# A change to a kernel

A Trainium2 kernel in Tile for eight cores. Each change is traced through the code before it is run; then its result is given, and at the end why.

## The inputs

From the reference program:

~~~python
D_MODEL = 2048
BATCH = 1
SEQ = 256
DEPTH = 1
HEAD_DIM = 128
ROPE_THETA = 10000.0
Q_BLOCK = 128
NEG_INF = -1e30
FOX_HEADS = 6
NSA_HEADS = 4
CMP_LEN = 32
CMP_STRIDE = 16
CMP_HIDDEN = 256
SLC_LEN = 64
SLC_TOPN = 16
WIN = 512
SLC_FORCE = 1e4
DSA_HEADS = 6
DSA_KV_RANK = 256
IDX_HEADS = 16
IDX_DIM = 64
IDX_TOPK_MAX = 256
D_FF = ((8 * D_MODEL + 3 * 256 - 1) // (3 * 256)) * 256
PLE_DIM = 256
ALPHA = (2 * DEPTH) ** 0.25
BETA = (8 * DEPTH) ** -0.25
IN_COLS = sum(w for _, w in SPLITS)
kernel_name = 'hybrid_fox_nsa_dsa_deepnorm'
_drawn_inputs = setup_float32
def setup_float32(seed: int = 0) -> dict:
    key = jax.random.key(0)
    ks = jax.random.split(key, 24)
    L, D = DEPTH, D_MODEL
    cw = CMP_LEN * HEAD_DIM
    def nrm(k, shape, s):
        return jax.random.normal(k, shape, jnp.float32) * s
    return {
        'x': nrm(ks[0], (BATCH, SEQ, D), 1.0),
        'p': nrm(ks[1], (DEPTH, BATCH, SEQ, PLE_DIM), 1.0),
        'w_in': nrm(ks[2], (L, D, IN_COLS), D ** -0.5),
        'fox_f_bias': 3.0 + nrm(ks[3], (L, FOX_HEADS), 0.5),
        'nsa_pe_k': nrm(ks[4], (L, CMP_LEN, HEAD_DIM), 0.1),
        'nsa_pe_v': nrm(ks[5], (L, CMP_LEN, HEAD_DIM), 0.1),
        'nsa_cmp_k1': nrm(ks[6], (L, cw, CMP_HIDDEN), cw ** -0.5),
        'nsa_cmp_k2': nrm(ks[7], (L, CMP_HIDDEN, HEAD_DIM), CMP_HIDDEN ** -0.5),
        'nsa_cmp_v1': nrm(ks[8], (L, cw, CMP_HIDDEN), cw ** -0.5),
        'nsa_cmp_v2': nrm(ks[9], (L, CMP_HIDDEN, HEAD_DIM), CMP_HIDDEN ** -0.5),
        'dsa_kv_norm': 1.0 + nrm(ks[10], (L, DSA_KV_RANK), 0.02),
        'dsa_kv_up': nrm(ks[11], (L, DSA_KV_RANK, 2 * HEAD_DIM), DSA_KV_RANK ** -0.5),
        'w_br_fox': nrm(ks[12], (L, FOX_HEADS * HEAD_DIM, D), (FOX_HEADS * HEAD_DIM) ** -0.5),
        'w_br_nsa': nrm(ks[13], (L, NSA_HEADS * HEAD_DIM, D), (NSA_HEADS * HEAD_DIM) ** -0.5),
        'w_br_dsa': nrm(ks[14], (L, DSA_HEADS * HEAD_DIM, D), (DSA_HEADS * HEAD_DIM) ** -0.5),
        'w_out': nrm(ks[15], (L, D, D), BETA * D ** -0.5),
        'ln1_g': 1.0 + nrm(ks[16], (L, D), 0.02),
        'ln1_b': nrm(ks[17], (L, D), 0.02),
        'w_ffn_in': nrm(ks[18], (L, D, 2 * D_FF), BETA * D ** -0.5),
        'w_ffn_out': nrm(ks[19], (L, D_FF, D), BETA * D_FF ** -0.5),
        'ln2_g': 1.0 + nrm(ks[20], (L, D), 0.02),
        'ln2_b': nrm(ks[21], (L, D), 0.02),
        'w_ple_in': nrm(ks[22], (L, PLE_DIM, D), BETA * PLE_DIM ** -0.5),
        'w_ple_gate': nrm(ks[23], (L, D, D), D ** -0.5),
    }
def setup_float32(seed=0):
    import zlib
    import numpy as np
    out = dict(_drawn_inputs(seed))
    spreads = {}
    factors = {'nsa_pe_k': 8.0,
     'nsa_pe_v': 7.818,
     'nsa_cmp_k1': 3.347,
     'nsa_cmp_k2': 3.238,
     'dsa_kv_norm': 8.0,
     'ln1_g': 8.341,
     'ln1_b': 8.123,
     'ln2_g': 8.657,
     'ln2_b': 8.327,
     'fox_f_bias': 3.867}
    for name, (base, spread) in spreads.items():
        noise = np.random.default_rng([zlib.crc32(name.encode()), seed]).standard_normal(out[name].shape)
        drawn = base * np.exp(spread * noise) if base else spread * noise
        out[name] = jnp.asarray(drawn.astype(out[name].dtype))
    for name, factor in factors.items():
        out[name] = (out[name] * factor).astype(out[name].dtype)
    return out
def setup_inputs():
    return {k: jnp.asarray(v).astype(jnp.bfloat16) for k, v in setup_float32(0).items()}
~~~

## The kernel

This version passes the check below. Parts that the changes do not touch are left out, as marked.

~~~python
import numpy as np
import ml_dtypes
import concourse.bass as bass
from concourse import mybir
BF = mybir.dt.bfloat16
F32 = mybir.dt.float32
I32 = mybir.dt.int32
ALU = mybir.AluOpType
ACT = mybir.ActivationFunctionType
AX = mybir.AxisListType
ALL8 = ("core_a", "core_b", "hbm")
NEG = -1e30
ALPHA = 2.0 ** 0.25
S = 256
D = 2048
FF = 704
def input_shard_spec():
    return {
        "nsa_cmp_k1": (None, None, ALL8),
        "nsa_cmp_v1": (None, None, ALL8),
        "w_br_fox": (None, None, ALL8),
        "w_br_nsa": (None, None, ALL8),
        "w_br_dsa": (None, None, ALL8),
        "w_out": (None, None, ALL8),
        "w_ffn_out": (None, ALL8, None),
        "w_ple_in": (None, None, ALL8),
        "w_ple_gate": (None, None, ALL8),
    }
def _rope(pos, dim):
    inv = (1.0 / (np.float32(10000.0) ** (np.arange(0, dim, 2, dtype=np.float32) / np.float32(dim)))).astype(np.float32)
    ang = np.asarray(pos, np.float32)[:, None] * inv[None, :]
    c = np.cos(ang).T
    s = np.sin(ang).T
    reps = 128 // dim
    cc = np.concatenate([c, c] * reps, 0)
    ss = np.concatenate([-s, s] * reps, 0)
    return cc.astype(np.float32), ss.astype(np.float32)
def _consts():
# ... lines 39 to 41 left out
    def put(name, a):
        nonlocal pos
        p, n = a.shape
        bf[:p, pos:pos + n] = a
        off[name] = (pos, n)
        pos += n
# ... lines 48 to 54 left out
    for i in range(2):
        L = np.zeros((128, 96), np.float32)
# ... lines 57 to 68 left out
    L = np.zeros((128, 128), np.float32)
# ... lines 70 to 73 left out
    L = np.zeros((128, 256), np.float32)
# ... lines 75 to 78 left out
    L = np.zeros((128, 32 + 16), np.float32)
# ... lines 80 to 105 left out
    for r in range(8):
# ... lines 107 to 109 left out
        cf[r, :, 128] = np.tile((qp >= 31).astype(np.float32), 4)
    return bf.astype(ml_dtypes.bfloat16), off, core.astype(ml_dtypes.bfloat16), f, cf, g.astype(ml_dtypes.bfloat16)
SLOTS = np.array([
# ... lines 113 to 121 left out
def kernel(tc, ins, outs):
# ... lines 123 to 133 left out
    V, A, T, G, SP = nc.vector, nc.scalar, nc.tensor, nc.gpsimd, nc.sync
    with tc.sbuf_pool(name="sb", bufs=1) as sb, tc.psum_pool(name="ps", bufs=8) as ps:
        def sbt(shape, dt, name, tag=None):
            return sb.tile(shape, dt, name=name, tag=tag or name)
        def pst(shape, dt, name):
            return ps.tile(shape, dt, name=name, tag="b")
# ... lines 140 to 163 left out
        def load(out, in_, depth=4, eng=None, after=None):
            i = (eng or SP).dma_start(out=out, in_=in_)
            if after is not None:
                tc.add_manual_dep(i.ins, after.ins.name, mybir.DependencyInfo(mybir.DependencyClass.Sync, mybir.DependencyReason.DATA), reason="load after send")
            if depth:
                if len(chain) >= depth:
                    tc.add_manual_dep(i.ins, chain[-depth].ins.name, mybir.DependencyInfo(mybir.DependencyClass.Sync, mybir.DependencyReason.DATA), reason="load throttle")
                chain.append(i)
            return i
# ... lines 173 to 198 left out
        ET = mybir.EngineType
        MS = tc.manual_schedule(engines={ET.PE, ET.DVE, ET.Activation, ET.SP, ET.Pool})
        with tc.collective(replica_groups=[list(range(8))], shared_outs=shared, sems=27) as cc, MS:
            sems = list(cc.sems)
            def bcast(sem, dst, src, repeat=None, rearrange=None):
                kw = dict(repeat=repeat) if repeat else dict(rearrange=rearrange)
                return cc.remote_dma_broadcast_einops(dst, src, remote_sem=sem, **kw)
            def C(name, p=128):
                o, n = off[name]
                return cbt[0:p, o:o + n]
            PERM64 = cfx[:, 0:128]
            DUP = cfx[:, 128:256]
            PDUP = cfx[:, 256:384]
            ISEL = cfx[:, 384:416]
# ... lines 213 to 217 left out
            def slot(j):
                return SP.value_load(d_slots[bass.ds(pid, 1), j:j + 1], min_val=0, max_val=11874 - 256)
# ... lines 220 to 244 left out
            G.memset(one6[:], 1.0)
            def warm(n):
                wup = pst([128, 256], F32, "wup")
                for _ in range(n):
                    T.matmul(wup[:], zero[:, 0:128], zero[:], start=True, stop=True)
            warm(6)
            for c in range(4):
                pp = pst([128, 4, 256], BF, "pp")
# ... lines 253 to 257 left out
                A.copy(xT[:, c * 4 + 2:c * 4 + 4, :], pp[:, 2:4])
                warm(3)
            def proj(w, m=128):
                zp = pst([m, 256], F32, "zp")
                for kt in range(16):
                    T.matmul(zp[:], w(kt), xT[:, kt, :], start=(kt == 0), stop=(kt == 15))
                return zp
            th = sbt([128, 3, 2, 2, 128], BF, "th")
            def gate(b, m):
                zp = proj(lambda kt: wg[b][:, kt, m * 128:(m + 1) * 128])
                for a in range(2):
                    A.activation(th[:, b, a, m, :].rearrange("p (r i) -> p r i", i=16), zp[:].rearrange("p (r a i) -> p r a i", a=2, i=16)[:, :, a, :], ACT.Tanh, scale=0.5)
            SC = 128.0 ** -0.5
            def topk():
                m8 = sbt([32, 8], F32, "m8")
                for _ in range(8):
                    V.max(m8[:], scw[:])
                    yield
                    V.match_replace(scw[:], m8[:], scw[:], -3.0e38)
                    yield
                V.tensor_scalar(scw[:], scw[:], -2.0e38, NEG, ALU.is_gt, ALU.mult)
                yield
                V.tensor_tensor(drhs[0:32, :], scw[:], ccbt[0:32, 0:256], ALU.add)
                yield
            tk_it = topk()
            def tk(n=1):
                for _ in range(n):
                    next(tk_it, None)
            def gates():
                for b, m in ((0, 0), (0, 1), (2, 0), (2, 1), (1, 0), (1, 1)):
                    zp = pst([128, 256], F32, "zg")
                    for kt in range(16):
                        T.matmul(zp[:], wg[b][:, kt, m * 128:(m + 1) * 128], xT[:, kt, :], start=(kt == 0), stop=(kt == 15))
                        if kt == 15:
                            for a in range(2):
                                A.activation(th[:, b, a, m, :].rearrange("p (r i) -> p r i", i=16), zp[:].rearrange("p (r a i) -> p r a i", a=2, i=16)[:, :, a, :], ACT.Tanh, scale=0.5)
                        yield
            gt_it = gates()
            def gt(n):
                for _ in range(n):
                    next(gt_it, None)
# ... lines 299 to 314 left out
            def load_wg(b):
                for h in range(4):
                    load(wg[b][:, 4 * h:4 * h + 4], win[:, 4 * h:4 * h + 4, bass.ds(5730 + b * 2048 + pid * 256, 256)])
            for h in range(2):
                load(wiq[:, 1, 8 * h:8 * h + 8], win[:, 8 * h:8 * h + 8, bass.ds(col[3], 128)])
            load_wg(0)
            for i, n in enumerate(("k", "v")):
                v = ins[f"nsa_cmp_{n}1"][0].rearrange("(l d) j -> d l j", d=128)
                for h in range(2):
                    load(w1[:, i, 16 * h:16 * h + 16], v[:, 16 * h:16 * h + 16])
            load(w2[0:32], ins["nsa_cmp_k2"][0].rearrange("(r p) d -> p r d", p=32), 0)
            load(w2[32:64], ins["nsa_cmp_v2"][0].rearrange("(r p) d -> p r d", p=32), 0)
            load_wg(2)
            load_wg(1)
            def late_small():
                for i, n in enumerate(["ln1_g", "ln1_b", "ln2_g", "ln2_b"]):
                    yield load(lnr[16 * i:16 * i + 16, :], ins[n][0].rearrange("(k p) -> k p", p=128), 0)
                yield load(xo[:], xv[:, :, bass.ds(pid * 256, 256)], 0)
                yield load(pt[:], ins["p"][0, 0].rearrange("(t p) c -> p t c", p=128), 0)
                yield load(wpi[:], ins["w_ple_in"][0].rearrange("(k p) c -> p k c", p=128), 0)
                for i, n in enumerate(["ln2_g", "ln2_b"]):
                    yield load(lgb[:, i, :], ins[n][:, bass.ds(pid * 256, 256)].broadcast_to([128, 256]), 0)
            smalls = late_small()
            zq = sbt([128, 2, 8, 32], BF, "zq")
            i_q = 0
            def qproj(j):
                zp = proj(lambda kt: wp1[:, kt, j * 128:(j + 1) * 128])
                A.activation(zq[:, j].rearrange("p s f -> p (s f)"), zp[:], ACT.Copy, scale=SC)
                return bcast(sems[2], q1[:, :, j, :], zq[:, j], rearrange="R p S f -> S p R f")
            i_q += qproj(0)
            i_q += qproj(1)
            fbf = sbt([6, 2], F32, "fbf")
            kvgf = sbt([128, 2], F32, "kvgf")
            kupg = sbt([128, 2, 256], BF, "kupg")
            dgf = sbt([128, 2, 128], F32, "dgf", tag="zik")
            onesF = sbt([128, 128], F32, "onesF")
            G.tensor_copy(kvgf[:], kvg[:])
            for k in range(2):
                G.tensor_scalar(kupg[:, k], kup[:, k], kvgf[:, k:k + 1], None, ALU.mult)
            G.tensor_copy(fbf[:, 0:1], fb[:])
            G.tensor_scalar(fbf[:, 1:2], fb[:], -1.0, None, ALU.mult)
            cc.wait_inc(sems[1], i_k, acquire=[e2])
            zp = proj(lambda kt: wiq[:, 0, kt, :])
            zs0 = sbt([128, 8, 32], F32, "zs0")
            V.tensor_copy(zs0[:].rearrange("p s f -> p (s f)"), zp[:])
            i_iq = bcast(sems[0], iq[:], zs0[:], rearrange="R p S f -> S p R f")
            o_, _ = off["perm64"]
            G.tensor_copy(cfx[:], cbt[:, o_:o_ + 432])
            scr = sbt([128, 2048], F32, "scr", tag="xtok")
            kt1 = sbt([128, 2, 2, 256], F32, "kt1", tag="wfi")
            kt0 = scr[:, 1024:1536].rearrange("p (a b) -> p a b", a=2)
            kdp = pst([128, 256], F32, "kdp")
            for k in range(2):
                T.matmul(kdp[:], kupg[:, k, 0:128], e2[:, 4, k, :], start=(k == 0), stop=(k == 1))
            kds = sbt([128, 256], BF, "kds")
            A.copy(kds[:], kdp[:])
            sq = sbt([128, 2, 256], BF, "sq")
            A.activation(sq[:], e2[:, 4], ACT.Square)
            fa = sbt([6, 2, 256], F32, "fa")
            zf = e2[0:6, 7, 0, :]
            A.activation(fa[:, 0], zf, ACT.Abs, bias=fbf[:, 0:1])
            A.activation(fa[:, 1], zf, ACT.Relu, scale=-1.0, bias=fbf[:, 1:2])
            A.activation(fa[:, 0], fa[:, 0], ACT.Exp, scale=-1.0)
            zkp = proj(lambda kt: wik[:, kt, :], 80)
            zik = sbt([80, 256], F32, "zikx", tag="one6")
            V.tensor_copy(zik[:], zkp[:])
            ziq = sbt([80, 32], F32, "ziq")
            V.tensor_copy(ziq[64:80, :], zik[64:80, bass.ds(vpid * 32, 32)])
            krp2 = pst([128, 2, 256], F32, "krp2")
            T.matmul(krp2[:], C("perm128"), e2[:, 5:7, 0, :], start=True, stop=True)
            krp = pst([128, 256], F32, "krp")
            T.matmul(krp[:], C("perm128"), kds[:], start=True, stop=True)
            gw = pst([128, 6], F32, "gw")
            for t in range(2):
                for k in range(2):
                    T.matmul(gw[:, 4 + t:5 + t], sq[:, k, t * 128:(t + 1) * 128], C("ones")[:, 0:1], start=(k == 0), stop=(k == 1))
            ikp = pst([128, 2, 256], F32, "ikp")
            T.matmul(ikp[:, 0, :], DUP[0:64], zik[0:64, :], start=True, stop=True)
            T.matmul(ikp[:, 1, :], PDUP[0:64], zik[0:64, :], start=True, stop=True)
            for hh in range(4):
                T.matmul(gw[32 * hh:32 * hh + 32, 0:4], ziq[64:80, :], cfx[64:80, 416 + 4 * hh:420 + 4 * hh], start=True, stop=True, tile_position=(64, 32 * hh))
            rr = sbt([128, 2, 2], F32, "rr2")
            A.activation(fa[:, 0], fa[:, 0], ACT.Ln, bias=1.0)
            A.activation(rr[:, 0], gw[:, 4:6], ACT.Ln, bias=eps6[:, 0:1], scale=1.0 / 256.0)
            A.activation(rr[:, 1], rr[:, 0], ACT.Exp, scale=-0.5)
            cc.wait_inc(sems[0], i_iq, acquire=[iq[:]])
            iqp = pst([128, 8, 32], F32, "iqp")
            T.matmul(iqp[:], PERM64, iq[:], start=True, stop=True)
            ikt = scr[:, 1536:2048].rearrange("p (a b) -> p a b", a=2)
            V.tensor_tensor(ikt[:, 0, :], ikp[:, 0, :], cft[:, 0:256], ALU.mult)
            V.tensor_tensor(ikt[:, 1, :], ikp[:, 1, :], cft[:, 256:512], ALU.mult)
            iqt = sbt([128, 2, 8, 32], F32, "iqt")
            V.tensor_tensor(iqt[:, 0], iq[:], ccft[:, 64:96].unsqueeze(1).broadcast_to([128, 8, 32]), ALU.mult)
            ikr = sbt([128, 256], F32, "ikr")
            V.tensor_tensor(ikr[:], ikt[:, 0, :], ikt[:, 1, :], ALU.add)
            V.tensor_tensor(iqt[:, 1], iqp[:], ccft[:, 96:128].unsqueeze(1).broadcast_to([128, 8, 32]), ALU.mult)
            gws = sbt([128, 4], F32, "gws")
            V.tensor_copy(gws[:], gw[:, 0:4])
            iqr = sbt([128, 8, 32], F32, "iqr")
            V.tensor_tensor(iqr[:], iqt[:, 0], iqt[:, 1], ALU.add)
            cc.wait_inc(sems[2], i_q, acquire=[q1[:]])
            qrp = pst([128, 10, 32], F32, "qrp")
# ... lines 417 to 441 left out
            for hf in range(2):
                lo = 64 * hf
                for u in range(2):
                    T.matmul(ips[hf][:, u, :], iqr[lo:lo + 64, 4 * u:4 * u + 4, :], ikr[lo:lo + 64, :], start=True, stop=True, tile_position=(lo, 0))
                A.activation(isc[:, 2 * hf:2 * hf + 2], ips[hf][:], ACT.Relu)
            zv = sbt([128, 2, 128], BF, "zv")
# ... lines 448 to 495 left out
            def smax(sc, P, n, name):
                nm = sbt([P, n], F32, name + "nm")
                V.tensor_reduce(nm[:], sc[:], AX.X, ALU.max, negate=True)
                return nm
            def sexp(sc, nm, P, n, name):
                pe_ = sbt([P, n, 256], BF, name + "p")
                sm = sbt([P, n], F32, name + "sm")
                for i in range(n):
                    A.activation(pe_[:, i, :], sc[:, i, :], ACT.Exp, bias=nm[:, i:i + 1], accum_out=sm[:, i:i + 1])
                return pe_, sm
            def snorm(pe_, sm, n):
                for i in range(n):
                    V.tensor_scalar(pe_[:, i, :], pe_[:, i, :], sm[:, i:i + 1], None, ALU.mult)
            def strans(pe_, P, n, name, ev):
                tp = pst([128, n, 2, P], BF, name + "tp")
                for i in range(n):
                    for kt in range(2):
                        T.transpose(tp[:, i, kt, :], pe_[:, i, kt * 128:(kt + 1) * 128], C("ident", P)[:, 0:P])
                pT = sbt([128, n, 2, P], BF, name + "pT")
                ev(pT[:], tp[:])
                return pT
            tk()
            nmF = smax(fs_, 96, 2, "fx")
            pF, smF = sexp(fs_, nmF, 96, 2, "fx")
            gt(4)
            ns_ = pst([128, 2, 256], F32, "nsc")
            for i in range(2):
# ... lines 523 to 526 left out
            pN, smN = sexp(ns_, nmN, 128, 2, "ns")
            gt(8)
            hp_ = pst([64, 15], F32, "hidp")
            for kv in range(2):
# ... lines 531 to 535 left out
            A.copy(hx[:, 0], hp_[:])
            gt(4)
            cc.wait_inc(sems[3], i_v, acquire=[v1[:]])
            gg = pst([128, 3], F32, "gg")
# ... lines 540 to 544 left out
            tk(2)
            V.reciprocal(smF[:], smF[:])
            tk()
            snorm(pF, smF, 2)
# ... lines 549 to 555 left out
            V.tensor_scalar(gsg[:], gsg[:], 0.5, 0.5, ALU.mult, ALU.add)
            V.reciprocal(smN[:], smN[:])
            tk()
            V.tensor_tensor(gsg[:, 0:1], gsg[:, 0:1], ccft[:, 128:129], ALU.mult)
# ... lines 560 to 565 left out
            tk(20)
            gt(8)
            pTf = strans(pF, 96, 2, "fx", A.copy)
            gt(6)
            oT = sbt([128, 16, 32], BF, "oT")
            of = pst([128, 6, 32], F32, "of")
# ... lines 572 to 576 left out
            i_f = bcast(sems[6], oF, oT[:, 0:6, :], repeat="R p h q -> S p R h q")
            gt(8)
            pTn = strans(pN, 128, 2, "ns", A.copy)
            gt(8)
            ds_ = pst([96, 2, 256], F32, "dsc")
            for i in range(2):
                T.matmul(ds_[:, i, :], C("rep3"), drhs[:], start=True, stop=False)
                T.matmul(ds_[:, i, :], qr[:, 3 * i:3 * i + 3, :], kdr[:], start=False, stop=True)
            nmD = smax(ds_, 96, 2, "ds")
            pD, smD = sexp(ds_, nmD, 96, 2, "ds")
            cc.wait_inc(sems[4], i_h, acquire=[hs[:]])
            gt(4)
            kcp = pst([128, 15], F32, "kcp")
            for r in range(8):
                T.matmul(kcp[:], w2[0:32, r, :], hs[0:32, r, :], start=(r == 0), stop=(r == 7))
            vcp = pst([15, 128], F32, "vcp")
            for r in range(8):
                T.matmul(vcp[:], hs[32:64, r, :], w2[32:64, r, :], start=(r == 0), stop=(r == 7), tile_position=(32, 0))
            kcs = sbt([128, 15], BF, "kcs")
            V.tensor_scalar(kcs[:], kcp[:], 0.5, None, ALU.mult)
            vc = sbt([15, 128], BF, "vc")
            A.activation(vc[:], vcp[:], ACT.Copy, scale=0.5)
            gt(4)
            kcr = pst([128, 15], F32, "kcr")
            T.matmul(kcr[:], C("perm128"), kcs[:], start=True, stop=True)
            kct = sbt([128, 2, 15], F32, "kct")
            V.tensor_tensor(kct[:, 0, :], kcs[:], cgt[:, 512:527], ALU.mult)
            V.tensor_tensor(kct[:, 1, :], kcr[:], cgt[:, 527:542], ALU.mult)
            kcc = sbt([128, 15], BF, "kcc")
            V.tensor_tensor(kcc[:], kct[:, 0, :], kct[:, 1, :], ALU.add)
            gt(4)
            csc = pst([128, 15], F32, "csc")
            T.matmul(csc[:], C("rep4"), ccbt[:, 256:271], start=True, stop=False)
            T.matmul(csc[:], qr[:, 6:10, :], kcc[:], start=False, stop=True)
            gt(2)
            cnm = sbt([128, 1], F32, "cnm")
            V.tensor_reduce(cnm[:], csc[:], AX.X, ALU.max, negate=True)
            cpe = sbt([128, 15], BF, "cpe")
            csm = sbt([128, 1], F32, "csm")
            cpe_ev = A.activation(cpe[:], csc[:], ACT.Exp, bias=cnm[:], accum_out=csm[:])
            V.reciprocal(smD[:], smD[:])
            snorm(pD, smD, 2)
            gt(4)
            pTd = strans(pD, 96, 2, "ds", V.tensor_copy)
            gt(3)
            od = pst([128, 2, 96], F32, "od")
            for i in range(2):
                for kt in range(2):
                    T.matmul(od[:, i, :], vd[:, kt, :], pTd[:, i, kt, :], start=(kt == 0), stop=(kt == 1))
            V.tensor_copy(oT[:, 10:16, :].rearrange("p h q -> p (h q)"), od[:].rearrange("p a b -> p (a b)"))
            i_d = bcast(sems[5], oD, oT[:, 10:16, :], repeat="R p h q -> S p R h q")
            V.reciprocal(csm[:], csm[:])
            V.tensor_scalar(cpe[:], cpe[:], csm[:], gsg[:, 0:1], ALU.mult, ALU.mult)
            ctp = pst([15, 128], BF, "ctp")
            T.transpose(ctp[:], cpe[:], C("ident"))
            cpT = sbt([15, 128], BF, "cpT")
            V.tensor_copy(cpT[:], ctp[:])
            gt(2)
            on = pst([128, 128], F32, "on")
            for i in range(2):
                for kt in range(2):
                    T.matmul(on[:], vsw[:, i, kt, :], pTn[:, i, kt, :], start=(i == 0 and kt == 0), stop=False)
            T.matmul(on[:], vc[:], cpT[:], start=False, stop=True)
            oN_ev = V.tensor_copy(oT[:, 6:10, :].rearrange("p h q -> p (h q)"), on[:])
            i_n = bcast(sems[7], oN, oT[:, 6:10, :], repeat="R p h q -> S p R h q")
            gt(96)
            wbr = sbt([128, 16, 256], BF, "wbr", tag="WB")
            for n, o, cnt in [("w_br_fox", 0, 6), ("w_br_dsa", 10, 6), ("w_br_nsa", 6, 4)]:
                v = ins[n][0].rearrange("(h p) c -> p h c", p=128)
                for h in range(0, cnt, cnt // 2):
                    load(wbr[:, o + h:o + h + cnt // 2], v[:, h:h + cnt // 2])
                    next(smalls, None)
            wo = sbt([128, 16, 256], BF, "wo", tag="WA")
            wov = ins["w_out"][0].rearrange("(k p) c -> p k c", p=128)
            for i in range(4):
                load(wo[:, 4 * i:4 * i + 4], wov[:, 4 * i:4 * i + 4])
                next(smalls, None)
            wfi = sbt([128, 16, 2, FF], BF, "wfi")
            wfiv = ins["w_ffn_in"][0].rearrange("(k p) c -> p k c", p=128)
            def wfi_loads():
                for lo, hi in ((0, 384), (384, 704)):
                    for ab in range(2):
                        for k in range(0, 16, 4):
                            g = yield
                            load(wfi[:, k:k + 4, ab, lo:hi], wfiv[:, k:k + 4, bass.ds(pid * FF + ab * 5632 + lo, hi - lo)], 3, after=g)
            wfi_it = wfi_loads()
            next(wfi_it)
            def ffn_loads(n, gate=None):
                for i in range(n):
                    try:
                        wfi_it.send(gate if i == 0 else None)
                    except StopIteration:
                        pass
            ffn_loads(1, cpe_ev)
            ffn_loads(3, oN_ev)
            wpg = sbt([128, 16, 256], BF, "wpg", tag="wg0")
            wfA = sbt([128, 2, D], BF, "wfA", tag="WC")
            wfB = sbt([128, 2, D], BF, "wfB", tag="wg1")
            wfC = sbt([128, 2, D], BF, "wfC", tag="wg2")
            wfo = [t[:, i] for t in (wfA, wfB, wfC) for i in range(2)]
            G.memset(wfC[64:128, 1, :], 0.0)
            def more_ffn_loads():
                wpgv = ins["w_ple_gate"][0].rearrange("(k p) c -> p k c", p=128)
                for i in range(4):
                    load(wpg[:, 4 * i:4 * i + 4], wpgv[:, 4 * i:4 * i + 4])
                for k in range(6):
                    n = 128 if k < 5 else 64
                    for hh in range(2):
                        load(wfo[k][0:n, hh * 1024:hh * 1024 + 1024], ins["w_ffn_out"][0, k * 128:k * 128 + n, hh * 1024:hh * 1024 + 1024])
            lnp_ = pst([128, 64], BF, "lnp_")
            T.transpose(lnp_[:], lnr[:], C("ident", 64)[:, 0:64])
            lnc = sbt([128, 4, 16], BF, "lnc")
            A.copy(lnc[:].rearrange("p a b -> p (a b)"), lnp_[:])
            lno = sbt([128, 4, 2], F32, "lno")
            V.tensor_copy(lno[:], lnc[:, :, bass.ds(vpid * 2, 2)])
            cc.wait_inc(sems[5], i_d, acquire=[oD])
            cc.wait_inc(sems[6], i_f, acquire=[oF])
            cc.wait_inc(sems[7], i_n, acquire=[oN])
            mx = sbt([128, 2, 2, 128], F32, "mx", tag="iqt")
            mt_ = sbt([128, 2, 2, 128], F32, "mt_")
            mb = sbt([128, 2, 2, 128], BF, "mb", tag="ksw")
            i_m = [0, 0]
            BRS = ((0, oF, 0, 6), (2, oD, 10, 6), (1, oN, 6, 4))
            i_m[0] = [None, None]
            for a in range(2):
                for ms in (((0,), (1,)) if a == 0 else ((0, 1),)):
                    m0, m1 = ms[0], ms[-1] + 1
                    for b, o_, lo, cnt in BRS:
                        mp = pst([128, 2, 128], F32, "mp")
                        for m in ms:
                            for h in range(cnt):
                                T.matmul(mp[:, m, :], wbr[:, lo + h, m * 128:(m + 1) * 128], o_[:, :, h, 16 * a:16 * a + 16], start=(h == 0), stop=(h == cnt - 1))
                        dst = mx if b == 0 else mt_
                        V.scalar_tensor_tensor(dst[:, a, m0:m1], th[:, b, a, m0:m1], 1.0, mp[:, m0:m1], ALU.add, ALU.mult)
                        if b == 2:
                            V.tensor_tensor(mx[:, a, m0:m1], mx[:, a, m0:m1], mt_[:, a, m0:m1], ALU.add)
                        if b == 1:
                            mb_ev = V.tensor_tensor(mb[:, a, m0:m1], mx[:, a, m0:m1], mt_[:, a, m0:m1], ALU.add)
                    if a == 0:
                        i_m[0][m0] = bcast(sems[(8, 25)[m0]], mall0[:, m0], mb[:, 0, m0], repeat="R p t -> S p R t")
                        ffn_loads((0, 1)[m0], mb_ev)
                    else:
                        i_m[1] = bcast(sems[9], mall[1], mb[:, 1], repeat="R p m t -> S p R m t")
                        ffn_loads(2, mb_ev)
            xop = pst([128, 2, 256], BF, "xop")
            for m in range(2):
# ... lines 723 to 734 left out
            ple = sbt([128, 2, 256], F32, "ple", tag="w2")
            def ple_proj():
                plp = pst([128, 2, 256], F32, "plp")
                for a in range(2):
                    for k in range(2):
                        T.matmul(plp[:, a, :], pTt[:, k, a], wpi[:, k, :], start=(k == 0), stop=(k == 1))
                A.activation(ple[:], plp[:], ACT.Copy, scale=0.5)
            for m in range(2):
                cc.wait_inc(sems[(8, 25)[m]], i_m[0][m], acquire=[mall0[:, m]])
            cc.wait_inc(sems[9], i_m[1], acquire=[mall[1]])
            onesf = sbt([8, 128], F32, "onesf", tag="drhs")
            G.memset(onesf[:], 1.0)
            hb = sbt([128, 2, 2, 128], BF, "hb", tag="zs0")
            def ln_send1():
                h = hp1[:, 1]
                hsd = sbt([128, 2, 130], BF, "hsd1", tag="nsp")
                for m in range(2):
                    V.tensor_scalar(hsd[:, m, 0:128], h[:, m, :], lno[:, 0, m:m + 1], None, ALU.mult)
                return bcast(sems[11], hall[1], hsd[:, :, 0:128], repeat="R p m t -> S p R m t")
            def ln_stat_send(h, a, sem, nm):
                A.copy(hb[:, 0], h)
                A.activation(hb[:, 1], h, ACT.Square)
                sp_ = pst([1, 2, 128], F32, "sp_")
                for m in range(2):
                    T.matmul(sp_[:], C("ones")[:, 0:1], hb[:, :, m, :], start=(m == 0), stop=(m == 1))
                ss = sbt([1, 256], F32, f"ss{a}", tag=("zik", "iqr")[a])
                V.tensor_copy(ss[:], sp_[:].rearrange("p a b -> p (a b)"))
                return bcast(sems[sem + 2], st[nm][:], ss[:], repeat="R p f -> S (R p) f")
            hp1 = sbt([128, 2, 2, 128], F32, "hp1", tag="iqt")
            i_l = [[[None, None], None], [None, None]]
            hsd0 = sbt([128, 2, 130], BF, "hsd0", tag="fxp")
            V.tensor_copy(hsd0[:, :, 128], lno[:, 0, :])
            V.tensor_copy(hsd0[:, :, 129], lno[:, 1, :])
            for m in range(2):
                op_ = pst([128, 128], F32, "op_")
                for n, k in enumerate([2 * r + mm for mm in range(2) for r in range(8)]):
                    T.matmul(op_[:], wo[:, k, m * 128:(m + 1) * 128], mall0[:, k % 2, k // 2, :], start=(n == 0), stop=(n == 15))
                hp_ev = V.scalar_tensor_tensor(hp1[:, 0, m], op_[:], 0.5, ax[:, 0, m], ALU.mult, ALU.add)
                V.tensor_scalar(hsd0[:, m, 0:128], hp1[:, 0, m], lno[:, 0, m:m + 1], None, ALU.mult)
                i_l[0][0][m] = bcast(sems[(10, 26)[m]], hall0[:, m], hsd0[:, m], repeat="R p t -> S p R t")
            ffn_loads(1, hp_ev)
            op_ = pst([128, 2, 128], F32, "op_")
            for m in range(2):
                for kt in range(16):
                    T.matmul(op_[:, m, :], wo[:, kt, m * 128:(m + 1) * 128], mall[1][:, kt // 2, kt % 2, :], start=(kt == 0), stop=(kt == 15))
                if m == 0:
                    i_l[0][1] = ln_stat_send(hp1[:, 0], 0, 10, 0)
            hp_ev = V.scalar_tensor_tensor(hp1[:, 1], op_[:], 0.5, ax[:, 1], ALU.mult, ALU.add)
            i_l[1][0] = ln_send1()
            ffn_loads(8, hp_ev)
            ple_proj()
            more_ffn_loads()
            mu1 = sbt([128, 2, 128], F32, "mu1", tag="cgt")
            tg = sbt([128, 2, 256], F32, "tg", tag="cfx")
            rs1 = sbt([128, 2, 128], F32, "rs1", tag="kupg")
            ah = sbt([128, 2, 2, 128], F32, "ah", tag="cft")
            ag = sbt([128, 2, 2], F32, "ag")
            V.tensor_scalar(ag[:], lno[:, 0:2, :], ALPHA, None, ALU.mult)
            def ln1_stats(a):
                cc.wait_inc(sems[12 + a], i_l[a][1], acquire=[st[a][:]])
                sp_ = pst([128, 2, 128], F32, "stp")
                T.matmul(sp_[:], onesf[:], st[a][:].rearrange("p (a b) -> p a b", a=2), start=True, stop=True)
                V.tensor_scalar(mu1[:, a], sp_[:, 0, :], 1.0 / D, None, ALU.mult)
                V.tensor_tensor(rs1[:, a], mu1[:, a], mu1[:, a], ALU.mult)
                V.scalar_tensor_tensor(rs1[:, a], sp_[:, 1, :], 1.0 / D, rs1[:, a], ALU.mult, ALU.subtract)
                A.activation(rs1[:, a], rs1[:, a], ACT.Sqrt, bias=eps6[:, 1:2])
                if a == 0:
                    V.reciprocal(rs1[:, a], rs1[:, a])
            wft = sbt([128, 16, 2, 64], BF, "wft", tag="wik")
            act = sbt([128, 2, 6, 128], BF, "act", tag="w1")
            G.memset(act[64:128, :, 5, :], 0.0)
            cd = sbt([128, 6, 2, 2], F32, "cd")
            cdx = sbt([64, 2], F32, "cdx")
            ftmp = {}
            def ffn_in(a, i):
                n = 130 if a == 0 else 128
                p = pst([128, 2, 130], F32, "fp")
                ks = [2 * r + m for m in range(2) for r in range(8)]
                for ab in range(2 if i < 5 else 1):
                    for x, kt in enumerate(ks):
                        rhs = hall0[:, kt % 2, kt // 2, :] if a == 0 else hall[1][:, kt // 2, kt % 2, :]
                        lhs = wfi[:, kt, ab, i * 128:(i + 1) * 128] if i < 5 else wft[:, kt]
                        T.matmul(p[:, ab, 0:n], lhs, rhs, start=(x == 0), stop=(x == 15))
                ftmp[a, i] = p
            pend = []
            def ffn_act(a, i):
                p = ftmp.pop((a, i))
                nn = 2 if i < 5 else 1
                if a == 0:
                    V.tensor_copy(cd[:, i, 0:nn], p[:, 0:nn, 128:130])
                    if i == 5:
                        V.tensor_copy(cdx[:], p[64:128, 0, 128:130])
                u = sbt([128, 2, 128], F32, f"u{i % 2}", tag=("ikr", "iqr")[i % 2])
                sa = sbt([128, 128], BF, f"sa{i % 2}")
                mu = mu1[:, a]
                if i < 5:
                    for ab in range(2):
                        V.scalar_tensor_tensor(u[:, ab], mu, cd[:, i, ab, 0:1], p[:, ab, 0:128], ALU.mult, ALU.subtract)
                    V.tensor_tensor(u[:], u[:], rs1[:, a].unsqueeze(1).broadcast_to([128, 2, 128]), ALU.mult)
                    A.activation(sa[:], u[:, 0], ACT.Silu, scale=-1.0, bias=cd[:, i, 0, 1:2])
                else:
                    V.scalar_tensor_tensor(u[:, 0], mu, cd[:, i, 0, 0:1], p[:, 0, 0:128], ALU.mult, ALU.subtract)
                    ffn_flush()
                    V.tensor_tensor(u[:, 0], u[:, 0], rs1[:, a], ALU.mult)
                    V.tensor_copy(u[0:64, 1], u[64:128, 0])
                    A.activation(sa[0:64], u[0:64, 0], ACT.Silu, scale=-1.0, bias=cd[0:64, 5, 0, 1:2])
                ffn_flush()
                pend.append((a, i, u, sa))
            def ffn_flush():
                if pend:
                    a, i, u, sa = pend.pop()
                    if i < 5:
                        V.scalar_tensor_tensor(act[:, a, i, :], u[:, 1], cd[:, i, 1, 1:2], sa[:], ALU.subtract, ALU.mult)
                    else:
                        V.scalar_tensor_tensor(act[0:64, a, 5, :], u[0:64, 1], cdx[:, 1:2], sa[0:64], ALU.subtract, ALU.mult)
            def own_h1(a):
                for m in range(2):
                    V.tensor_tensor(ah[:, a, m, :], hp1[:, a, m, :], mu1[:, a], ALU.subtract)
                    V.tensor_tensor(ah[:, a, m, :], ah[:, a, m, :], rs1[:, a], ALU.mult)
                    V.tensor_scalar(ah[:, a, m, :], ah[:, a, m, :], ag[:, 0, m:m + 1], ag[:, 1, m:m + 1], ALU.mult, ALU.add)
            fsd = sbt([128, 2, 16, 128], BF, "fsd", tag="xtok")
            def ffn_out(a):
                inc = []
                for q in range(4):
                    two = q == 3 or a == 1 and q == 1
                    if two:
                        pp = [pst([128, 2, 128], F32, "fo2") for _ in range(2)]
                        ap = [pp[mm // 2][:, mm % 2, :] for mm in range(4)]
                    else:
                        p = pst([128, 4, 128], F32, "fo")
                        ap = [p[:, mm, :] for mm in range(4)]
                    mk = [(mm, k) for mm in range(4) for k in range(6)]
                    if a == 1 and q == 0:
                        mk = [(mm, k) for mm in range(4) for k in range(4)] + [(mm, k) for k in (4, 5) for mm in range(4)]
                    kout = a == 1 and q == 0
                    for n, (mm, k) in enumerate(mk):
                        i = 4 * q + mm
                        m = i if a == 0 else 2 * (i % 8) + i // 8
                        T.matmul(ap[mm], wfo[k][:, m * 128:(m + 1) * 128], act[:, a, k, :], start=(n == 0 if kout else k == 0), stop=(n == 23 if kout else k == 5))
                    if two:
                        V.tensor_copy(fsd[:, a, 4 * q:4 * q + 2, :], pp[0][:])
                        A.copy(fsd[:, a, 4 * q + 2:4 * q + 4, :], pp[1][:])
                    else:
                        (V.tensor_copy if q % 2 == 0 else A.copy)(fsd[:, a, 4 * q:4 * q + 4, :], p[:])
                    if a == 1 and q % 2 == 1:
                        j = q // 2
                        inc.append(bcast(sems[(15, 23)[j]], rsj[:, j], fsd[:, 1, 8 * j:8 * j + 8, :], rearrange="R p S t -> S p R t"))
                if a == 0:
                    return bcast(sems[14], rs[0], fsd[:, 0].rearrange("p (s j) t -> p s j t", j=2), rearrange="R p S j t -> S p R j t")
                return inc
# ... lines 885 to 890 left out
            def ln2(a):
                cc.wait_inc(sems[14 + a], i_r[a], acquire=[rs[a]])
                p = h2p[a] = pst([128, 2, 128], F32, "rsum")
                for r in range(8):
                    T.matmul(p[:], C("ident"), rs[a][:, r], start=(r == 0), stop=(r == 7))
                hsd = h2s[a] = sbt([128, 2, 130], BF, f"hsd{a}", tag=("fxp", "nsp")[a])
                V.tensor_tensor(hsd[:, :, 0:128], ah[:, a], p[:], ALU.subtract)
                A.activation(hb[:, a], hsd[:, :, 0:128], ACT.Square)
                i_2[a][0] = bcast(sems[16 + a], h2all[a], hsd[:, :, 0:128], repeat="R p m t -> S p R m t")
            def ln2_half(m):
                cc.wait_inc(sems[(15, 23)[m]], i_r[1][m], acquire=[rsj[:, m]])
                if m == 0:
                    h2p[1] = pst([128, 2, 128], F32, "rsum")
                    h2s[1] = sbt([128, 2, 130], BF, "hsd1", tag="nsp")
                    i_2[1][0] = [None, None]
                p, hsd = h2p[1], h2s[1]
                for r in range(8):
                    T.matmul(p[:, m], C("ident"), rsj[:, m, r], start=(r == 0), stop=(r == 7))
                V.tensor_tensor(hsd[:, m, 0:128], ah[:, 1, m], p[:, m], ALU.subtract)
                A.activation(hb[:, 1, m], hsd[:, m, 0:128], ACT.Square)
                i_2[1][0][m] = bcast(sems[(17, 24)[m]], h2m[:, m], hsd[:, m, 0:128], repeat="R p t -> S p R t")
            def ln2_hp(a):
                V.tensor_tensor(hp2[:, a], ah[:, a], h2p[a][:], ALU.subtract)
# ... lines 914 to 919 left out
            def ple_cd():
                p = pst([33, 256], F32, "cdp")
                for kt in range(16):
                    T.matmul(p[:], lng[:, kt, :], wpg[:, kt, :], start=(kt == 0), stop=(kt == 15))
                A.copy(cdr[0][:], p[0:1, :])
                A.copy(cdr[1][:], p[32:33, :])
                for i in range(4):
                    G.tensor_tensor(wpg[:, 4 * i:4 * i + 4], wpg[:, 4 * i:4 * i + 4], lnc[:, 2, 4 * i:4 * i + 4].unsqueeze(2).broadcast_to([128, 4, 256]), ALU.mult)
            def ple_cd2():
                p = pst([128, 2, 256], F32, "cdp2")
                for x in range(2):
                    T.matmul(p[:, x], onesf[0:1, :], cdr[x][:], start=True, stop=True)
                A.copy(cdb[:], p[:])
# ... lines 933 to 936 left out
            def ln2_pr(a):
                pr = prs[a] = pst([128, 2, 128], F32, "pr")
                for m in range(2):
                    T.matmul(pr[:, m, :], hp2[:, a, m, :], identf[:], start=True, stop=True)
            def ln2_stats(a):
                sp_ = pst([1, 2, 128], F32, "sp_")
                for m in range(2):
                    T.matmul(sp_[:, 0], C("ones")[:, 0:1], h2s[a][:, m, 0:128], start=(m == 0), stop=(m == 1))
                for m in range(2):
                    T.matmul(sp_[:, 1], C("ones")[:, 0:1], hb[:, a, m], start=(m == 0), stop=(m == 1))
                ss = sbt([1, 256], F32, f"ss{a}", tag=("zik", "iqr")[a])
                A.copy(ss[:], sp_[:].rearrange("p a b -> p (a b)"))
                if a == 1:
                    t = mu1[:].rearrange("p a b -> p (a b)")
                    G.tensor_tensor(t, t, lgb[:, 0], ALU.mult)
                i_2[a][1] = bcast(sems[18 + a], st[2 + a][:], ss[:], repeat="R p f -> S (R p) f")
            onesD = sbt([8, 1], F32, "onesD")
            G.memset(onesD[:], 1.0 / D)
            def ln2_stats2(a):
                c = colst[:, a]
                cc.wait_inc(sems[18 + a], i_2[a][1], acquire=[st[2 + a][:]])
                stt = st[2 + a]
                pc = pst([128, 2], F32, "pc")
                for x in range(2):
                    T.matmul(pc[:, x:x + 1], stt[:, 128 * x:128 * x + 128], onesD[:], start=True, stop=True)
                V.tensor_scalar(c[:, 4:5], pc[:, 0:1], -1.0, None, ALU.mult)
                V.tensor_tensor(c[:, 0:1], c[:, 4:5], c[:, 4:5], ALU.mult)
                V.scalar_tensor_tensor(c[:, 1:2], pc[:, 1:2], 1e-5, c[:, 0:1], ALU.add, ALU.subtract)
                G.tensor_tensor(c[:, 2:3], c[:, 1:2], eps6[:, 2:3], ALU.pow)
                V.tensor_scalar(wrk[:, a], cdb[:, 0], c[:, 4:5], None, ALU.mult)
            G.tensor_tensor(res[:], ple[:], lgb[:, 1].unsqueeze(1).broadcast_to([128, 2, 256]), ALU.add)
            def ln2_res0():
                c = colst[:, 0]
                V.tensor_tensor(c[:, 5:6], c[:, 4:5], c[:, 2:3], ALU.mult)
                t = mu1[:].rearrange("p a b -> p (a b)")
                A.activation(t, prs[0][:].rearrange("p m f -> p (m f)"), ACT.Identity, scale=c[:, 2:3], bias=c[:, 5:6])
            def ln2_res0p():
                t = mu1[:].rearrange("p a b -> p (a b)")
                G.tensor_tensor(res[:, 0], t, res[:, 0], ALU.add)
            prg = rs1[:].rearrange("p a b -> p (a b)")
            def ln2_prg():
                V.tensor_tensor(prg, prs[1][:].rearrange("p m f -> p (m f)"), lgb[:, 0], ALU.mult)
            def ln2_w1():
                V.scalar_tensor_tensor(prg, lgb[:, 0], colst[:, 1, 4:5], prg, ALU.mult, ALU.add)
            def ln2_res1():
                V.scalar_tensor_tensor(res[:, 1], prg, colst[:, 1, 2:3], res[:, 1], ALU.mult, ALU.add)
            osd = sbt([128, 2, 256], BF, "osd", tag="zk")
            pgs = [None, None]
            def ple_mm(a, lo=0, hi=16):
                if lo == 0:
                    pgs[a] = pst([128, 256], F32, "pg")
                if a == 0 and lo == 0:
                    cc.wait_inc(sems[16], i_2[0][0], acquire=[h2all[0]])
                if a == 1 and lo % 8 == 0:
                    m = lo // 8
                    cc.wait_inc(sems[(17, 24)[m]], i_2[1][0][m], acquire=[h2m[:, m]])
                for k in range(lo, hi):
                    lhs = h2all[0][:, k // 2, k % 2, :] if a == 0 else h2m[:, k // 8, k % 8, :]
                    kt = k if a == 0 else 2 * (k % 8) + k // 8
                    T.matmul(pgs[a][:], lhs, wpg[:, kt, :], start=(k == 0), stop=(k == 15))
            def ple_z(a):
                V.tensor_tensor(wrk[:, a], wrk[:, a], pgs[a][:], ALU.add)
                V.scalar_tensor_tensor(wrk[:, a], wrk[:, a], colst[:, a, 2:3], cdb[:, 1], ALU.mult, ALU.add)
                A.activation(tg[:, a], wrk[:, a], ACT.Tanh, scale=0.5)
            def ple_out(a):
                V.tensor_tensor(tg[:, a], tg[:, a], ple[:, a], ALU.mult)
                return V.tensor_tensor(osd[:, a], tg[:, a], res[:, a], ALU.add)
            def ple_send(a):
                if a == 0:
                    return [bcast(sems[20], oal[a], osd[:, a], repeat="R p c -> S p R c")]
                return [bcast(sems[21 + h], oal[a][64 * h:64 * h + 64], osd[64 * h:64 * h + 64, a], repeat="R p c -> S p R c") for h in range(2)]
            ov = out[0].rearrange("(r a i) d -> a r i d", a=2, i=16)
            def emit_out(a, inc, gate=None):
                if a == 0:
                    cc.wait_inc(sems[20], inc[0], acquire=[oal[a]])
                    load(ov[a], oal[a].rearrange("p r c -> p (r c)"), 0, after=gate)
                else:
                    for h in range(2):
                        o = oal[a][64 * h:64 * h + 64]
                        cc.wait_inc(sems[21 + h], inc[h], acquire=[o])
                        SP.dma_start(out=ov[a, 4 * h:4 * h + 4], in_=o.rearrange("p r c -> p (r c)"))
            i_r = [None, None]
            for m in range(2):
                cc.wait_inc(sems[(10, 26)[m]], i_l[0][0][m], acquire=[hall0[:, m]])
            cc.wait_inc(sems[11], i_l[1][0], acquire=[hall[1]])
            ffn_in(0, 0)
            i_l[1][1] = ln_stat_send(hp1[:, 1], 1, 10 + 1, 1)
            G.tensor_copy(wft[:, :, 0], wfi[:, :, 0, 640:704])
            G.tensor_copy(wft[:, :, 1], wfi[:, :, 1, 640:704])
            ln1_stats(0)
            ffn_in(0, 1)
            ffn_act(0, 0)
            ffn_in(0, 2)
            ffn_act(0, 1)
            ffn_in(0, 3)
            ln1_stats(1)
            ffn_act(0, 2)
            ple_cd()
            ffn_act(0, 3)
            ffn_in(0, 4)
            ffn_act(0, 4)
            V.reciprocal(rs1[:, 1], rs1[:, 1])
            ffn_in(0, 5)
            ffn_act(0, 5)
            ffn_flush()
            ffn_in(1, 0)
            ffn_in(1, 1)
            ple_cd2()
            i_r[0] = ffn_out(0)
            ffn_act(1, 0)
            own_h1(0)
            ffn_act(1, 1)
            ffn_in(1, 2)
            ffn_act(1, 2)
            ffn_in(1, 3)
            ln2(0)
            ffn_act(1, 3)
            ffn_in(1, 4)
            ln2_stats(0)
            ffn_act(1, 4)
            ffn_in(1, 5)
            ple_mm(0, 0, 8)
            ffn_act(1, 5)
            ffn_flush()
            own_h1(1)
            ln2_hp(0)
            i_r[1] = ffn_out(1)
            ln2_half(0)
            ln2_stats2(0)
            ln2_pr(0)
            ple_mm(0, 8, 11)
            ln2_res0()
            ln2_half(1)
            ple_mm(0, 11, 16)
            ln2_stats(1)
            ln2_res0p()
            ln2_hp(1)
            ple_z(0)
            ple_out(0)
            i_o0 = ple_send(0)
            ple_mm(1, 0, 8)
            ple_mm(1, 8, 11)
            ln2_stats2(1)
            ple_mm(1, 11, 16)
            ln2_pr(1)
            ln2_prg()
            ple_z(1)
            ln2_w1()
            ln2_res1()
            o_ev = ple_out(1)
            emit_out(0, i_o0)
            i_o1 = ple_send(1)
            emit_out(1, i_o1)
~~~

## The check

Each version is built for the chip and then run in the instruction-level simulator with its race detector on. The run must end, and the outputs must be finite and agree with the reference within bounds. A version can fail by a data race, a semaphore race, a deadlock, NaN or inf, wrong values, a read of memory that it has not written, or a refusal by the build. The simulator fills memory that was never written with NaN and refuses most reads of bytes that still belong to an earlier tile. Tile gives a tile its slot at its first write; tiles of one tag take their slots in the order in which the code first writes them, while other ready work may be reordered; a deadlock over slots is found when the kernel is built.

## Change 1, to the kernel above

~~~diff
--- before.py
+++ after.py
@@ -363,6 +363,7 @@
             scr = sbt([128, 2048], F32, "scr", tag="xtok")
             kt1 = sbt([128, 2, 2, 256], F32, "kt1", tag="wfi")
             kt0 = scr[:, 1024:1536].rearrange("p (a b) -> p a b", a=2)
+            warm(13)
             kdp = pst([128, 256], F32, "kdp")
             for k in range(2):
                 T.matmul(kdp[:], kupg[:, k, 0:128], e2[:, 4, k, :], start=(k == 0), stop=(k == 1))
@@ -627,6 +628,7 @@
             i_d = bcast(sems[5], oD, oT[:, 10:16, :], repeat="R p h q -> S p R h q")
             V.reciprocal(csm[:], csm[:])
             V.tensor_scalar(cpe[:], cpe[:], csm[:], gsg[:, 0:1], ALU.mult, ALU.mult)
+            gt(6)
             ctp = pst([15, 128], BF, "ctp")
             T.transpose(ctp[:], cpe[:], C("ident"))
             cpT = sbt([15, 128], BF, "cpT")
@@ -668,7 +670,7 @@
                     except StopIteration:
                         pass
             ffn_loads(1, cpe_ev)
-            ffn_loads(3, oN_ev)
+            ffn_loads(4, oN_ev)
             wpg = sbt([128, 16, 256], BF, "wpg", tag="wg0")
             wfA = sbt([128, 2, D], BF, "wfA", tag="WC")
             wfB = sbt([128, 2, D], BF, "wfB", tag="wg1")
@@ -781,7 +783,7 @@
                     i_l[0][1] = ln_stat_send(hp1[:, 0], 0, 10, 0)
             hp_ev = V.scalar_tensor_tensor(hp1[:, 1], op_[:], 0.5, ax[:, 1], ALU.mult, ALU.add)
             i_l[1][0] = ln_send1()
-            ffn_loads(8, hp_ev)
+            ffn_loads(7, hp_ev)
             ple_proj()
             more_ffn_loads()
             mu1 = sbt([128, 2, 128], F32, "mu1", tag="cgt")
@@ -809,7 +811,7 @@
             def ffn_in(a, i):
                 n = 130 if a == 0 else 128
                 p = pst([128, 2, 130], F32, "fp")
-                ks = [2 * r + m for m in range(2) for r in range(8)]
+                ks = [2 * r + m for m in range(2) for r in range(8)] if a + i == 0 else range(16)
                 for ab in range(2 if i < 5 else 1):
                     for x, kt in enumerate(ks):
                         rhs = hall0[:, kt % 2, kt // 2, :] if a == 0 else hall[1][:, kt // 2, kt % 2, :]
@@ -817,6 +819,7 @@
                         T.matmul(p[:, ab, 0:n], lhs, rhs, start=(x == 0), stop=(x == 15))
                 ftmp[a, i] = p
             pend = []
+            nact = [1]
             def ffn_act(a, i):
                 p = ftmp.pop((a, i))
                 nn = 2 if i < 5 else 1
@@ -824,8 +827,9 @@
                     V.tensor_copy(cd[:, i, 0:nn], p[:, 0:nn, 128:130])
                     if i == 5:
                         V.tensor_copy(cdx[:], p[64:128, 0, 128:130])
-                u = sbt([128, 2, 128], F32, f"u{i % 2}", tag=("ikr", "iqr")[i % 2])
-                sa = sbt([128, 128], BF, f"sa{i % 2}")
+                nact[0] ^= 1
+                u = sbt([128, 2, 128], F32, f"u{nact[0]}", tag=("ikr", "iqr")[nact[0]])
+                sa = sbt([128, 128], BF, f"sa{nact[0]}")
                 mu = mu1[:, a]
                 if i < 5:
                     for ab in range(2):
@@ -1028,22 +1032,22 @@
             ffn_act(0, 0)
             ffn_in(0, 2)
             ffn_act(0, 1)
+            ln1_stats(1)
+            ffn_in(1, 0)
+            ffn_act(0, 2)
+            V.reciprocal(rs1[:, 1], rs1[:, 1])
             ffn_in(0, 3)
-            ln1_stats(1)
-            ffn_act(0, 2)
+            ffn_act(1, 0)
+            ffn_in(0, 4)
+            ffn_act(0, 3)
             ple_cd()
-            ffn_act(0, 3)
-            ffn_in(0, 4)
             ffn_act(0, 4)
-            V.reciprocal(rs1[:, 1], rs1[:, 1])
             ffn_in(0, 5)
             ffn_act(0, 5)
             ffn_flush()
-            ffn_in(1, 0)
             ffn_in(1, 1)
             ple_cd2()
             i_r[0] = ffn_out(0)
-            ffn_act(1, 0)
             own_h1(0)
             ffn_act(1, 1)
             ffn_in(1, 2)
~~~

### Trace

1. Hunks in order.
 - `warm(13)` before `kdp`: one PSUM tile `wup` (tag "b", 8 slots), 13 matmuls reading `zero`.
 - `gt(6)` before `ctp`: six more steps of the `gates()` generator, touching `zg`, `wg`, `xT`.
 - `ffn_loads(3, oN_ev)` becomes 4, and `ffn_loads(8, hp_ev)` becomes 7: DMA chunks into `wfi`.
 - `ks` in `ffn_in` becomes `range(16)` except when `a + i == 0`: order of contraction tiles.
 - `nact` replaces `i % 2`: choice of tags "ikr"/"iqr" for `u`, and of `sa0`/`sa1`.
 - Call order: `ln1_stats(1)`, `ffn_in(1, 0)`, the reciprocal of `rs1[:, 1]` and `ffn_act(1, 0)` move earlier; `ple_cd()` moves later by one act.

2. `warm(13)`. Each trip is `T.matmul(wup[:], zero[:, 0:128], zero[:], start=True, stop=True)`, a 256-column fp32 output of 1024 bytes, within one 2 KiB bank. Nothing reads `wup`, so its slot is released after the thirteenth write. The shape and operands equal those of `warm(6)`, so legality is the same instruction again. Can the extra slot block a later tile? Allocations around it are `zp` (iq), `wup`, `kdp`, `zkp`, `krp2`, `krp`, `gw`, `ikp`, `iqp`, `qrp`. Taken strictly in turn over eight slots, `iqp` would need `zp`, which `V.tensor_copy(zs0...)` has already consumed, and `qrp` would need `wup`, which has no reader. Neither depends on later work, so no cycle arises.

3. Is `zero` still holding its bytes at that point? Its allocation and memset lie in left-out lines. The printed tags reused between `warm(3)` and this place are "zik" for `dgf` and "xtok" and "wfi" for `scr` and `kt1`; `zs0`, `kupg` and others carry their own names. None is named "zero", but a shared tag chosen in the hidden allocation cannot be excluded from the printed lines. This stays a small residue of risk.

4. `gt(6)`. The generator yields 6 x 16 = 96 times. The printed calls before this place sum to 4+8+4+8+6+8+8+4+4+4+2+4+3 = 67; the new call reaches 73, then `gt(2)` gives 75, if no left-out line adds more. `next(gt_it, None)` tolerates exhaustion, and `gt(96)` finishes whatever remains. So all six gates are still produced before `th` is read by `scalar_tensor_tensor` in the merge loop.
 Step 73 is in the fifth gate, `b=1, m=0`. Its weights come from `load_wg(1)`, issued long before. The open `zg` occupies its own bank beside `ctp` and `on`, so no `start=True` of another group clears its bits: the Trainium skill's PSUM page says a first matmul clears its whole 2 KiB bank on the quadrants written, and separate tiles sit in separate banks. Few tiles lie between its opening and `gt(96)`: no slot is starved.

5. Load counts. `wfi_loads` makes 2 halves x 2 `ab` x 4 = 16 chunks. Before: 1+3, then 0+1 in the m-loop, 2, 1, 8 = 15 + 1 = 16. After: 1+4+0+1+2+1+7 = 16. The primed `next` stops at the first yield; each `send` loads one chunk, and the sixteenth raises StopIteration, which is caught. The fifth chunk is `ab=1, k=0, lo=0`, a region disjoint from the first four in the same tile `wfi`. Its gate is only the throttle on `chain[-3]`, an older load, because `gate` is passed for `i == 0` alone. Does it overwrite `kt1`, which shares tag "wfi"? The first load of that tile has already had to take the slot after `kt1`, so the fifth adds no new hazard.

6. `ks`. For `a=0, i=1` the order is 0,1,2,...,15; `rhs` is `hall0[:, kt % 2, kt // 2, :]` and `lhs` is `wfi[:, kt, ...]`, both keyed by the same `kt`. For kt=0, 7, 15 the pairs are (0,0), (1,3), (1,7). `start=(x == 0)` and `stop=(x == 15)` follow the position. A `range` can be iterated again for `ab=1`. Only fp32 summation order changes. Both halves of `hall0` are awaited on `sems[10]` and `sems[26]` before `ffn_in(0, 0)`, so interleaving the halves reads nothing early.

7. `nact`. It starts at 1 and flips first, giving (0,0)->0, (0,1)->1, (0,2)->0, (1,0)->1, (0,3)->0, (0,4)->1, (0,5)->0, (1,1)->1, (1,2)->0, (1,3)->1, (1,4)->0, (1,5)->1. Would plain `i % 2` have clashed? Yes: (0,2) then (1,0) would both be 0, and the pending `u` would still be unread. The toggle avoids this: at every call the pending entry uses the other tag, and the flush in call n reads u(n-1) before call n+1 rewrites that slot. For (0,5), `ffn_flush()` runs mid-way on the tag-1 entry of (0,4); the second flush finds `pend` empty.

8. Tag "iqr" also carries `ss1`. First writes run: `ss1` in `ln_stat_send`, then u of (0,1), (1,0), (0,4), (1,1), (1,3), (1,5), then `ss1` in `ln2_stats(1)`. The last u is consumed by the `ffn_flush()` after `ffn_act(1, 5)`, ahead of `ln2_stats(1)`. Order of first writes and order of releases agree.

9. Moved chain for a=1. `ln1_stats(1)` waits on `sems[13]` for `i_l[1][1]`, which `ln_stat_send(hp1[:, 1], 1, 11, 1)` sends right after `ffn_in(0, 0)`. That send precedes the wait on every core, so no cross-core circle forms.
 `ffn_in(1, 0)` reads `hall[1]`, awaited on `sems[11]` earlier. `V.reciprocal(rs1[:, 1], rs1[:, 1])` follows the Sqrt and precedes `ffn_act(1, 0)`, which multiplies by `rs1[:, 1]`. It is called once only, since the old line is removed. `cd[:, 0]`, needed by (1,0), is written in `ffn_act(0, 0)`; (1,1) to (1,5) come after their (0,i). Its flush occurs in `ffn_act(0, 3)` and writes `act[:, 1, 0, :]`, disjoint from `act[:, 0]`.

10. PSUM in the new order. From `ln1_stats(1)` to `ple_cd()`, at most the current `fp`, one older `fp`, a `stp` and `cdp` are open together. `ffn_in(1, 0)` is consumed two acts later rather than after `ffn_out(0)`, so it holds its slot for less time. `fp` is 2 x 130 x 4 = 1040 bytes, one bank. Each key of `ftmp` is inserted once and popped once.

11. `ple_cd()` moves after `ffn_act(0, 3)`. It still precedes `ple_cd2()`, which reads `cdr`, and its GpSimd scaling of `wpg` still precedes `ple_mm(0, 0, 8)`. `more_ffn_loads` has queued `wpg` beforehand. All of `act[:, 0]` is complete at the `ffn_flush()` before `ffn_out(0)`; (1,0) is flushed inside `ffn_act(0, 3)`, well before `ffn_out(1)`.

12. Weighing. No certain fault was met. The riskiest new access is `ffn_act(1, 0)` interleaved between a=0 acts while a `u` is pending; `nact[0] ^= 1` closes it, with the single reciprocal placed ahead. The residue is the unseen tag of `zero`. The forecast is that the version passes.

Verdict before the run: it passes the check (chance of passing: 88 in 100).

### Result

The version passed the check.

## Why change 1 passed

A near version deadlocked:

~~~text
concourse.bass_interp.DeadlockException: Deadlock detected!
Tile u0_1493 (needed by I-1495, InstTensorScalarPtr from kernel.py::834) is waiting for a slot of tag 'ikr' of pool 'sb' (bufs=1); all of that tag's slots are held by u0_1452.
If the tiles on a line above must be live at the same time, raise bufs= for their tag or give some of them another tag.
Core 0, ins I-1496, InstTensorScalarPtr from kernel.py::834 deadlocked waiting for instruction I-1495, InstTensorScalarPtr from kernel.py::834 to start in instruction I-1496
[cut]
~~~

From that version to this one:

~~~diff
--- before.py
+++ after.py
@@ -820,4 +820,5 @@
                 ftmp[a, i] = p
             pend = []
+            nact = [1]
             def ffn_act(a, i):
                 p = ftmp.pop((a, i))
@@ -827,6 +828,7 @@
                     if i == 5:
                         V.tensor_copy(cdx[:], p[64:128, 0, 128:130])
-                u = sbt([128, 2, 128], F32, f"u{i % 2}", tag=("ikr", "iqr")[i % 2])
-                sa = sbt([128, 128], BF, f"sa{i % 2}")
+                nact[0] ^= 1
+                u = sbt([128, 2, 128], F32, f"u{nact[0]}", tag=("ikr", "iqr")[nact[0]])
+                sa = sbt([128, 128], BF, f"sa{nact[0]}")
                 mu = mu1[:, a]
                 if i < 5:
~~~

The easiest place to break is the interleaved `ffn_act(1, 0)`. Each call makes its first write of `u` before it calls `ffn_flush()`. That flush is the last reader of the previous call's `u`. With `bufs=1` per tag and the Vector order fixed by `tc.manual_schedule`, two consecutive calls must therefore use different tags whenever an entry is pending.

The new order runs `ffn_act(0, 2)` and then `ffn_act(1, 0)`. Under the near version's `i % 2` both choose 0, so both take tag "ikr". Its message fits: `u0_1493` "is waiting for a slot of tag 'ikr'", "held by u0_1452". I-1496 in turn waits for I-1495, and both come from line 834, which by the hunk's numbering is the write of `u[:, ab]` in the `ab` loop. The flush that would free `u0_1452` stands behind them in the Vector program order.

`nact[0] ^= 1` makes the choice follow call order: (0,2) gets 0, (1,0) gets 1, (0,3) gets 0. A pending `u` then never shares a tag with the next. In the old call order `i % 2` was enough: the a=0 acts alternated, and a `ffn_flush()` preceded `ffn_act(1, 0)`.

The message gives the one slot of tag 'ikr' (`bufs=1`) and its holder; that the slot is held until all accesses to the tile have run is how Tile releases a tile.

On a chip. No chip run of this version is shown, and a pass in the simulator leaves that open.

The trace in hindsight. The forecast was right. Step 7 decided it: it named the (0,2)/(1,0) clash under `i % 2` and the toggle that removes it, which is the near version's deadlock.

False words: step 1, "later by one act". `ple_cd()` followed three `ffn_act` calls and now follows five, so it moves by two. Step 7, "at every call the pending entry uses the other tag": at (0,0) and at (1,1) `pend` is empty. At the other ten calls the tags do differ. Step 7 also says that the pending `u` "would still be unread": the multiply by `rs1` and the Silu of (0,2) have already read it, and only the flush's read of `u[:, 1]` is outstanding.

The other recounts hold: 16 loads on both sides, 67 then 73 then 75 gate steps, and the iqr order.

Step 3 rested on left-out lines; the pass settles that doubt about `zero` for the simulator. Step 4's count also depends on left-out lines adding no `gt` call.

To carry over. When calls that share a deferred flush are reordered under a `tc.manual_schedule` that fixes the engine's order and their tile tag is chosen from a loop index, list the tags in the new call order and check that no call first writes a single-slot tag whose pending tile is read only by that call's later flush.
